# A change to a kernel

A Trainium2 kernel in Tile for eight cores. Each change is traced through the code before it is run; then its result is given, and at the end why.

## The inputs

From the reference program:

~~~python
D_MODEL = 1024
BATCH = 1
SEQ = 1024
DEPTH = 1
D_MIX = 2 * D_MODEL
GLA_HEADS = 4
GLA_DV = D_MIX // 2
GLA_DK = GLA_DV // 2
GLA_HEAD_K = GLA_DK // GLA_HEADS
GLA_HEAD_V = GLA_DV // GLA_HEADS
GLA_GATE_RANK = 16
GLA_GATE_TAU = 16.0
GLA_CHUNK = 64
SSD_DINNER = D_MIX - GLA_DV
SSD_HEADDIM = 64
SSD_HEADS = SSD_DINNER // SSD_HEADDIM
SSD_GROUPS = 2
SSD_HPG = SSD_HEADS // SSD_GROUPS
SSD_STATE = 64
SSD_CONV = 4
SSD_CHUNK = 64
SSD_CONV_DIM = SSD_DINNER + 2 * SSD_GROUPS * SSD_STATE
IN_SIZES = (GLA_DK, GLA_DK, GLA_DV, GLA_DV, GLA_GATE_RANK, SSD_DINNER, SSD_CONV_DIM, SSD_HEADS)
D_IN_PROJ = GLA_DK * 2 + GLA_DV * 2 + GLA_GATE_RANK + SSD_DINNER + SSD_CONV_DIM + SSD_HEADS
MEM_LEN = 256
MEM_HEADS = 4
MEM_HEAD_DIM = D_MODEL // MEM_HEADS
PEER_HEADS = 8
PEER_N_KEYS = 128
PEER_EXPERTS = PEER_N_KEYS * PEER_N_KEYS
PEER_KEY_DIM = 128
PEER_HALF = PEER_KEY_DIM // 2
PEER_TOPK = 16
PEER_BLOCK = 64
DEEPNORM_ALPHA = (2.0 * DEPTH) ** 0.25
LN_EPS = 1e-5
~~~

The reference program's inputs, by name, type and shape, before any split over the cores:

~~~text
x: bfloat16 [1, 1024, 1024]
mem: bfloat16 [1, 256, 1024]
w_in: bfloat16 [1, 1024, 5408]
gla_wg2: bfloat16 [1, 16, 512]
gla_bg: bfloat16 [1, 512]
gla_norm_g: bfloat16 [1, 256]
ssd_conv_w: bfloat16 [1, 4, 1280]
ssd_conv_b: bfloat16 [1, 1280]
ssd_dt_bias: bfloat16 [1, 16]
ssd_a_log: bfloat16 [1, 16]
ssd_d: bfloat16 [1, 16]
ssd_norm_g: bfloat16 [1, 1024]
w_out: bfloat16 [1, 2048, 1024]
ln1_g: bfloat16 [1, 1024]
ln1_b: bfloat16 [1, 1024]
ca_wq: bfloat16 [1, 1024, 1024]
ca_wk: bfloat16 [1, 1024, 1024]
ca_wv: bfloat16 [1, 1024, 1024]
ca_wo: bfloat16 [1, 1024, 1024]
ln2_g: bfloat16 [1, 1024]
ln2_b: bfloat16 [1, 1024]
peer_wq: bfloat16 [1, 1024, 1024]
peer_keys: bfloat16 [1, 2, 128, 64]
peer_u: bfloat16 [1, 16384, 1024]
peer_v: bfloat16 [1, 16384, 1024]
ln3_g: bfloat16 [1, 1024]
ln3_b: bfloat16 [1, 1024]
~~~

## The kernel

This version passes the check below. Parts that the changes do not touch are left out, as marked.

~~~python
import concourse.bass as bass
import concourse.tile as tile
from concourse import mybir
from concourse.kernels.custom_comms.mesh import tile_mesh_einops_device
F32 = mybir.dt.float32
BF = mybir.dt.bfloat16
HF = mybir.dt.float16
U32 = mybir.dt.uint32
I32 = mybir.dt.int32
AF = mybir.ActivationFunctionType
OP = mybir.AluOpType
AX = mybir.AxisListType
RG = [list(range(8))]
ALL8 = ("core_a", "core_b", "hbm")
ALPHA = 2.0 ** 0.25
_DBG = None
def input_shard_spec():
    return {
        "peer_u": (None, ALL8, None),
        "peer_v": (None, ALL8, None),
        "ca_wk": (None, None, ALL8),
        "ca_wv": (None, None, ALL8),
    }
def kernel(tc, ins, outs):
    nc = tc.nc
    V, A, T, P, SP = nc.vector, nc.scalar, nc.tensor, nc.gpsimd, nc.sync
# ... lines 27 to 31 left out
    def dbg(n, ap):
        if _DBG is not None:
            _DBG(tc, n, ap)
    def bc(ap, shape):
        return ap.broadcast_to(shape)
    with tc.sbuf_pool(name="main", bufs=1) as mp, tc.psum_pool(name="ps", bufs=8) as pp:
        def psum(shape=(128, 512), dt=F32):
            return pp.tile(list(shape), dt, name="pb", tag="pb")
        def big(n, shape, dt, tag):
            return mp.tile(list(shape), dt, name=n, tag=tag)
        dif = mp.tile([128, 128], F32, name="dif")
        P.iota(dif[:], pattern=[[1, 128]], base=0, channel_multiplier=-1, allow_small_or_imprecise_dtypes=True)
        identb = mp.tile([128, 128], BF, name="identb")
        identh = mp.tile([128, 128], HF, name="identh")
        V.tensor_single_scalar(identb[:], dif[:], 0.0, op=OP.is_equal)
        V.tensor_single_scalar(identh[:], dif[:], 0.0, op=OP.is_equal)
        Ub = mp.tile([128, 128], BF, name="Ub")
        V.tensor_single_scalar(Ub[:], dif[:], 0.0, op=OP.is_ge)
        Lst = mp.tile([128, 128], F32, name="Lst")
        V.tensor_single_scalar(Lst[:], dif[:], 0.0, op=OP.is_lt)
        onesf = mp.tile([128, 128], F32, name="onesf")
        V.memset(onesf[:], 1.0)
        onesb = mp.tile([128, 128], BF, name="onesb")
# ... lines 55 to 59 left out
        prow = mp.tile([12, 128], BF, name="prow")
        hrow = mp.tile([1, 6], BF, name="hrow")
        wg2 = mp.tile([16, 128], BF, name="wg2")
        A.dma_start(out=hrow[:, 0:2], in_=ins["ssd_dt_bias"][0:1, bass.ds(pidA * 2, 2)])
        A.dma_start(out=hrow[:, 2:4], in_=ins["ssd_a_log"][0:1, bass.ds(pidA * 2, 2)])
        A.dma_start(out=hrow[:, 4:6], in_=ins["ssd_d"][0:1, bass.ds(pidA * 2, 2)])
        A.dma_start(out=prow[0:1, :], in_=ins["gla_bg"][0:1, bass.ds((pidA // 2) * 128, 128)])
        A.dma_start(out=wg2[:], in_=ins["gla_wg2"][0, :, bass.ds((pidA // 2) * 128, 128)])
        A.dma_start(out=prow[1:2, :], in_=ins["gla_norm_g"][0:1, bass.ds((pidA % 2) * 128, 128)])
        A.dma_start(out=prow[2:3, :], in_=ins["ssd_conv_b"][0:1, bass.ds(pidA * 128, 128)])
        A.dma_start(out=prow[4:8, :], in_=ins["ssd_conv_w"][0, :, bass.ds(pidA * 128, 128)])
        A.dma_start(out=prow[3:4, :].rearrange("p (b c) -> p b c", b=2), in_=ins["ssd_conv_b"][0:1, 1024:1280].rearrange("o (b g c) -> o b g c", b=2, g=2)[:, :, bass.ds(pidA // 4, 1), :].rearrange("o b g c -> o b (g c)"))
# ... lines 72 to 75 left out
        def mt(n, shape, dt, tag=None):
            return pm.tile(list(shape), dt, name=n, tag=tag or n)
        W = mt("W", [128, 8, 786], BF)
# ... lines 79 to 81 left out
        def ldw(c0, n, off):
            SP.dma_start(out=W[:, :, c0:c0 + n], in_=win[:, :, bass.ds(off, n)])
# ... lines 84 to 96 left out
        dskf = mt("dskf", [128, 1], F32)
        nbg = mt("nbg", [128, 1], F32)
        keys = mp.tile([128, 2, 64], BF, name="keys")
        SP.dma_start(out=keys[:], in_=ins["peer_keys"][0].rearrange("s k d -> k s d"))
        lrow = mp.tile([40, 128], BF, name="lrow")
        for j, nme in enumerate(["ln1_g", "ln1_b", "ln2_g", "ln2_b", "ssd_norm_g"]):
            SP.dma_start(out=lrow[8 * j:8 * j + 8, :], in_=ins[nme][0].rearrange("(k p) -> k p", p=128))
        lnpf = mp.tile([128, 5, 8], F32, name="lnpf")
        memt = mp.tile([128, 2, 1024], BF, name="memt", tag="ust")
        SP.dma_start(out=memt[:], in_=ins["mem"][0].rearrange("(n p) d -> p n d", p=128))
        wkv = mp.tile([128, 2, 8, 128], BF, name="wkv", tag="ust2")
# ... lines 108 to 112 left out
        xown = mp.tile([128, 1024], BF, name="xown")
# ... lines 114 to 148 left out
        def projT(c0, n, M=128, W=W):
            ps_ = psum()
            for k in range(8):
                T.matmul(ps_[:M, :], lhsT=W[:, k, c0:c0 + M], rhs=xT[:, k, 512 * n:512 * (n + 1)], start=(k == 0), stop=(k == 7))
            return ps_
        preX = mt("preX", [128, 1027], HF)
# ... lines 155 to 159 left out
        p1 = projT(oX, 1)
        A.activation(preX[:, 515:1027], p1[:], AF.Copy)
        pg = psum([16, 8, 128], HF)
        for i in range(8):
            T.transpose(pg[:, i, :], gl[:, i, :], identh[:])
        glT = mt("glT", [16, 8, 128], HF)
        V.tensor_copy(glT[:], pg[:])
# ... lines 167 to 169 left out
        for n in range(2):
            pz = psum()
            T.matmul(pz[:], lhsT=wg2[:], rhs=glT[:, 4 * n:4 * n + 4, :], start=True, stop=True)
            A.activation(spl[:, 4 * n:4 * n + 4, :], pz[:].rearrange("p (a b) -> p a b", a=4), AF.Softplus, scale=-1.0, bias=nbg[:, 0:1])
        msk = mt("msk", [128, 8, 128], BF)
# ... lines 175 to 178 left out
        for n in range(2):
            cs = slice(4 * n, 4 * n + 4)
            V.tensor_tensor_scan(bcum[:, cs].rearrange("p a b -> p (a b)"), msk[:, cs].rearrange("p a b -> p (a b)"), spl[:, cs].rearrange("p a b -> p (a b)"), 0.0, op0=OP.mult, op1=OP.add)
            V.tensor_tensor(out=bm[:, cs], in0=bcum[:, cs], in1=bc(bcum[:, cs, 63:64], [128, 4, 128]), op=OP.subtract)
            V.tensor_scalar(bm[:, cs], bm[:, cs], 1280.0, -1280.0, op0=OP.min, op1=OP.max)
        ea = mt("ea", [128, 2], F32)
        A.activation(ea[:], hpf[:, 2:4], AF.Exp)
        av = mt("av", [128, 8, 2], F32)
        V.scalar_tensor_tensor(av[:], dt[:], -1.0, bc(ea[:].unsqueeze(1), [128, 8, 2]), op0=OP.mult, op1=OP.mult)
        ah = mt("ah", [128, 2, 8, 2], BF)
        V.tensor_copy(ah[:, 0], av[:])
        V.tensor_tensor(out=ah[:, 1], in0=av[:], in1=ah[:, 0], op=OP.subtract)
        E1 = mt("E1", [128, 8, 128], F32)
        E2 = mt("E2", [128, 8, 128], F32)
        for n in range(2):
            cs = slice(4 * n, 4 * n + 4)
            A.activation(E2[:, cs], bm[:, cs], AF.Exp, scale=1.0 / 16)
            A.activation(E1[:, cs], bm[:, cs], AF.Exp, scale=-1.0 / 16)
        em = mt("em", [128, 3, 8], F32)
        A.activation(em[:, 2, :], bm[:, :, 127], AF.Exp, scale=-1.0 / 16)
        A.activation(em[:, 0, :], bcum[:, :, 63], AF.Exp, scale=-1.0 / 16)
        A.activation(em[:, 1, :], bcum[:, :, 127], AF.Exp, scale=-1.0 / 16)
        for n in range(2):
            p2 = projT(oB, n)
            V.tensor_copy(preB[:, 3 + 512 * n:3 + 512 * (n + 1)], p2[:])
        dg = mt("dg", [128, 8, 128], BF)
        for j in range(8):
            V.tensor_scalar_mul(dg[:, j, :], identb[:], prf[:, 4 + j:5 + j])
        prv = psum([128, 2, 16])
        T.matmul(prv[:, 0, :], lhsT=Lst[:], rhs=av[:].rearrange("p a b -> p (a b)"), start=True, stop=True)
        T.matmul(prv[:, 1, :], lhsT=onesf[:], rhs=av[:].rearrange("p a b -> p (a b)"), start=True, stop=True)
        prvs = mt("prvs", [128, 2, 16], F32)
        V.tensor_copy(prvs[:], prv[:])
        cumf = mt("cumf", [128, 16], F32)
        V.tensor_tensor(out=cumf[:], in0=prvs[:, 1, :], in1=prvs[:, 0, :], op=OP.subtract)
        erv = mt("erv", [128, 2, 8, 2], F32)
        A.activation(erv[:].rearrange("p a b c -> p a (b c)"), prvs[:], AF.Exp)
        dtd = mt("dtd", [128, 8, 2], F32)
        V.tensor_tensor(out=dtd[:], in0=dt[:], in1=erv[:, 0], op=OP.mult)
        cd = erv[:, 1]
        Lm = mt("Lm", [128, 8, 2, 128], HF)
        Ld = mp.tile([128, 2, 4, 128], F32, name="Ld", tag="recv")
        ecum = mt("ecum", [128, 8, 128], HF)
        for c2 in range(4):
            pl = psum([128, 2, 2, 128])
            for m in range(4):
                c, h = 2 * c2 + m // 2, m % 2
                for q in range(2):
                    T.matmul(pl[:, m // 2, h, :], lhsT=bc(ah[:, q, c, h:h + 1], [128, 128]), rhs=Ub[:], start=(q == 0), stop=(q == 1))
            for m in range(4):
                V.tensor_scalar(Ld[:, c2 % 2, m, :], pl[:, m // 2, m % 2, :], cumf[:, 4 * c2 + m:4 * c2 + m + 1], 0.0, op0=OP.subtract, op1=OP.min)
            for h in range(2):
                hs = slice(64 * h, 64 * h + 64)
                A.activation(ecum[hs, 2 * c2:2 * c2 + 2, :], pl[hs, :, h, :], AF.Exp)
            lex = A.activation(Lm[:, 2 * c2:2 * c2 + 2].rearrange("p a b t -> p (a b) t"), Ld[:, c2 % 2], AF.Exp)
        qt = mt("qt", [128, 8, 128], BF)
        kt = mt("kt", [128, 8, 128], BF)
        for n in range(2):
            pk = projT(oK, n)
            V.tensor_tensor(out=kt[:, 4 * n:4 * n + 4, :].rearrange("p a b -> p (a b)"), in0=pk[:], in1=E2[:, 4 * n:4 * n + 4, :].rearrange("p a b -> p (a b)"), op=OP.mult)
        for n in range(2):
            pq = projT(oQ, n)
            V.scalar_tensor_tensor(qt[:, 4 * n:4 * n + 4, :].rearrange("p a b -> p (a b)"), pq[:], 128.0 ** -0.5, E1[:, 4 * n:4 * n + 4, :].rearrange("p a b -> p (a b)"), op0=OP.mult, op1=OP.mult)
        xc = mt("xc", [128, 1024], HF)
        Bt = mt("Bt", [64, 1024], HF)
        Ct = mt("Ct", [64, 1024], HF)
        for n in range(2):
            sl = slice(512 * n, 512 * (n + 1))
            p2 = psum()
            for j in range(4):
                T.matmul(p2[:], lhsT=dg[:, 4 + j, :], rhs=preB[:, 512 * n + j:512 * n + j + 512], start=(j == 0), stop=(j == 3))
            with tc.issue_after(lex.ins):
                A.activation(Bt[:, sl], p2[0:64, :], AF.Silu, bias=prf[0:64, 3:4])
                A.activation(Ct[:, sl], p2[64:128, :], AF.Silu, bias=prf[64:128, 3:4])
        for n in range(2):
            sl = slice(512 * n, 512 * (n + 1))
            p1 = psum()
            for j in range(4):
                T.matmul(p1[:], lhsT=dg[:, j, :], rhs=preX[:, 512 * n + j:512 * n + j + 512], start=(j == 0), stop=(j == 3))
            with tc.issue_after(lex.ins):
                A.activation(xc[:, sl], p1[:], AF.Silu, bias=prf[:, 2:3])
        sr = mt("sr", [128, 1024], HF)
        sz = mt("sz", [128, 1024], HF)
        def gate_proj(c0, dst, W=W):
            for n in range(2):
                pz_ = projT(c0, n, W=W)
                with tc.issue_after(lex.ins):
                    A.activation(dst[:, 512 * n:512 * (n + 1)], pz_[:], AF.Silu)
        pkt = psum([128, 8, 128], BF)
        for c in range(8):
            T.transpose(pkt[:, c, :], kt[:, c, :], identb[:])
        ktT = mt("ktT", [128, 8, 128], BF, tag="preX")
        V.tensor_copy(ktT[:], pkt[:])
        U2 = mt("U2", [128, 8, 128], F32, tag="bcum")
        for n in range(2):
            pu = psum([128, 4, 128])
            for m in range(4):
                c = 4 * n + m
                T.matmul(pu[:, m, :], lhsT=ktT[:, c, :], rhs=vt[:, c, :], start=True, stop=True)
            V.tensor_tensor(out=U2[:, 4 * n:4 * n + 4, :], in0=pu[:], in1=bc(em[:, 2, 4 * n:4 * n + 4].unsqueeze(2), [128, 4, 128]), op=OP.mult)
        Pm = mt("Pm", [128, 8, 128], HF)
        for n in range(2):
            psx = psum([128, 4, 128])
            for m in range(4):
                c = 4 * n + m
                T.matmul(psx[:, m, :], lhsT=kt[:, c, :], rhs=qt[:, c, :], start=True, stop=True)
            V.tensor_tensor(out=Pm[:, 4 * n:4 * n + 4, :], in0=psx[:], in1=bc(Ub[:].unsqueeze(1), [128, 4, 128]), op=OP.mult)
        pbt = psum([128, 8, 64], HF)
        for c in range(8):
            T.transpose(pbt[:, c, :], Bt[:, 128 * c:128 * (c + 1)], identh[0:64, 0:64])
        BT = mt("BT", [128, 8, 64], HF)
        A.activation(BT[:], pbt[:], AF.Copy)
        pxt = psum([128, 8, 2, 64], HF)
        for c in range(8):
            T.transpose(pxt[:, c].rearrange("p a b -> p (a b)"), xc[:, 128 * c:128 * (c + 1)], identh[:])
        xdt = mt("xdt", [128, 8, 2, 64], HF, tag="preB")
        xdd = mt("xdd", [128, 8, 2, 64], HF)
        V.tensor_tensor(out=xdd[:], in0=pxt[:], in1=bc(dtd[:].unsqueeze(3), [128, 8, 2, 64]), op=OP.mult)
        V.tensor_tensor(out=xdt[:], in0=pxt[:], in1=bc(dt[:].unsqueeze(3), [128, 8, 2, 64]), op=OP.mult)
        pH = [psum([64, 4, 128]) for _ in range(2)]
        for c in range(7):
            T.matmul(pH[c // 4][:, c % 4, :], lhsT=BT[:, c, :], rhs=xdd[:, c].rearrange("p a b -> p (a b)"), start=True, stop=True)
        CBm = mt("CBm", [128, 8, 128], HF, tag="dg")
        Sc = mt("Sc", [128, 8, 2, 128], HF, tag="spl")
        for n in range(2):
            pc = psum([128, 4, 128])
            for m in range(4):
                c = 4 * n + m
                T.matmul(pc[:, m, :], lhsT=Bt[:, 128 * c:128 * (c + 1)], rhs=Ct[:, 128 * c:128 * (c + 1)], start=True, stop=True)
            V.tensor_tensor(out=CBm[:, 4 * n:4 * n + 4], in0=pc[:], in1=bc(Ub[:].unsqueeze(1), [128, 4, 128]), op=OP.mult)
            V.tensor_tensor(out=Sc[:, 4 * n:4 * n + 4], in0=bc(CBm[:, 4 * n:4 * n + 4].unsqueeze(2), [128, 4, 2, 128]), in1=Lm[:, 4 * n:4 * n + 4], op=OP.mult)
        gate_proj(oR, sr)
        gate_proj(0, sz, Wz)
        Hs = mt("Hs", [64, 8, 128], F32, tag="E2")
        H16 = mt("H16", [64, 8, 128], HF)
        Sst = mt("Sst", [128, 8, 128], F32, tag="bm")
        S16 = mt("S16", [128, 8, 128], HF)
        for c in range(1, 8):
            if c == 1:
                st = U2[:, 0, :]
            else:
                prev = U2[:, 0, :] if c == 2 else Sst[:, c - 1, :]
                V.scalar_tensor_tensor(Sst[:, c, :], prev, em[:, 1, c - 1:c], U2[:, c - 1, :], op0=OP.mult, op1=OP.add)
                st = Sst[:, c, :]
            A.activation(S16[:, c, :], st, AF.Copy, scale=em[:, 0, c:c + 1])
        send = send32[:].rearrange("p a b -> p (a b)").bitcast(HF).rearrange("p (a b) -> p a b", a=8)
        sq = mt("sq", [128, 1024], BF, tag="msk")
        for n in range(2):
            po = psum([128, 4, 128])
            for m in range(4):
                c = 4 * n + m
                T.matmul(po[:, m, :], lhsT=vt[:, c, :], rhs=Pm[:, c, :], start=True, stop=(c == 0))
                if c > 0:
                    T.matmul(po[:, m, :], lhsT=S16[:, c, :], rhs=qt[:, c, :], start=False, stop=True)
            A.activation(sq[:, 512 * n:512 * (n + 1)], po[:].rearrange("p a b -> p (a b)"), AF.Square)
            V.scalar_tensor_tensor(send[:, 4 * n:4 * n + 4, 0:128], po[:], prf[:, 1:2], sr[:, 512 * n:512 * (n + 1)].rearrange("p (a b) -> p a b", a=4), op0=OP.mult, op1=OP.mult)
        for c in range(1, 8):
            u = pH[(c - 1) // 4][:, (c - 1) % 4, :]
            if c == 1:
                V.tensor_copy(Hs[:, 1, :], u)
            else:
                for h in range(2):
                    V.scalar_tensor_tensor(Hs[:, c, 64 * h:64 * h + 64], Hs[:, c - 1, 64 * h:64 * h + 64], cd[0:64, c - 1, h:h + 1], u[:, 64 * h:64 * h + 64], op0=OP.mult, op1=OP.add)
            A.activation(H16[:, c, :], Hs[:, c, :], AF.Copy)
        for n in range(2):
            pss = psum([128, 4, 128])
            T.matmul(pss[:].rearrange("p a b -> p (a b)"), lhsT=onesb[:], rhs=sq[:, 512 * n:512 * (n + 1)], start=True, stop=True)
            A.activation(send32[:, 4 * n:4 * n + 4, 128:256], pss[:], AF.Copy)
        for n in range(2):
            py = psum([128, 4, 128])
            for m in range(4):
                c = 4 * n + m
                for h in range(2):
                    T.matmul(py[64 * h:64 * h + 64, m, :], lhsT=xdt[:, c, h, :], rhs=Sc[:, c, h, :], start=True, stop=True)
            yo = psum([128, 4, 128])
            for m in range(4):
                c = 4 * n + m
                if c == 0:
                    continue
                T.matmul(yo[:, m, :], lhsT=H16[:, c, :], rhs=Ct[:, 128 * c:128 * (c + 1)], start=True, stop=True)
            t1 = mt("t1_%d" % n, [128, 4, 128], F32, tag="E1")
            if n == 0:
                V.memset(t1[:, 0, :], 0.0)
            m0 = 1 if n == 0 else 0
            V.tensor_tensor(out=t1[:, m0:, :], in0=yo[:, m0:, :], in1=ecum[:, 4 * n + m0:4 * n + 4, :], op=OP.mult)
            V.scalar_tensor_tensor(t1[:].rearrange("p a b -> p (a b)"), xc[:, 512 * n:512 * (n + 1)], dskf[:, 0:1], t1[:].rearrange("p a b -> p (a b)"), op0=OP.mult, op1=OP.add)
            V.tensor_tensor(out=t1[:], in0=py[:], in1=t1[:], op=OP.add)
            V.tensor_tensor(out=send[:, 4 * n:4 * n + 4, 128:256], in0=t1[:], in1=sz[:, 512 * n:512 * (n + 1)].rearrange("p (a b) -> p a b", a=4), op=OP.mult)
        rv32 = mp.tile([128, 8, 256], F32, name="recv", tag="recv")
        recv = rv32[:].rearrange("p a b -> p (a b)").bitcast(HF).rearrange("p (a b) -> p a b", a=8)
        tile_mesh_einops_device(tc, rv32[:], send32[:], rearrange="R p S f -> S p R f", replica_groups=RG)
        dbg("send", send32[:])
        pint = mp.tile([128, 1], I32, name="pint")
        pin = P.memset(pint[:], 0)
        tc.keep_in_program_order(pin)
        memT = mp.tile([128, 8, 256], BF, name="memT", tag="memT")
        for n in range(2):
            pmm = psum([128, 8, 128], BF)
            for k in range(8):
                T.transpose(pmm[:, k, :], memt[:, n, 128 * k:128 * (k + 1)], identb[:])
            A.activation(memT[:, :, 128 * n:128 * (n + 1)], pmm[:], AF.Copy)
        pkv = psum()
        for k in range(8):
            T.matmul(pkv[:, 0:256], lhsT=wkv[:, 0, k, :], rhs=memT[:, k, :], start=(k == 0), stop=(k == 7))
        for n in range(2):
            for k in range(8):
                T.matmul(pkv[:, 256 + 128 * n:384 + 128 * n], lhsT=memT[:, k, 128 * n:128 * (n + 1)], rhs=wkv[:, 1, k, :], start=(k == 0), stop=(k == 7))
        kvs = mp.tile([128, 512], HF, name="kvs", tag="kvs")
        V.tensor_copy(kvs[:], pkv[:])
        kva = mp.tile([128, 8, 512], HF, name="kva", tag="T2")
        with tc.issue_after(pin.ins):
            tile_mesh_einops_device(tc, kva[:], kvs[:], repeat="R p f -> S p R f", replica_groups=RG, stream="kv")
        pky = psum([128, 128], BF)
        T.transpose(pky[:], keys[:].rearrange("p a b -> p (a b)"), identb[:])
        keyT = mp.tile([128, 128], BF, name="keyT")
        V.tensor_copy(keyT[:], pky[:])
        plr = psum([128, 40], BF)
        T.transpose(plr[:], lrow[:], identb[0:40, 0:40])
        V.tensor_copy(lnpf[:].rearrange("p a b -> p (a b)"), plr[:])
        pm_cm.__exit__(None, None, None)
        p2_cm = tc.sbuf_pool(name="p2", bufs=1, reuse_waits="tile")
        p2 = p2_cm.__enter__()
        uTs = []
        p2_u = []
        for n in range(16):
            p2_u.append(p2.tile([128, 8, 128], BF, name="uT%d" % n, tag="uv%d" % n))
            SP.dma_start(out=p2_u[n][:].rearrange("p k d -> p (k d)"), in_=ins["peer_u"][0, 128 * n:128 * (n + 1), :])
        def emit_ut(n):
            pt = psum([128, 8, 128], BF)
            for k in range(8):
                T.transpose(pt[:, k, :], p2_u[n][:, k, :], identb[:])
            uTs.append(p2_u[n])
            return n, pt
        def emit_ue(np_, dve=False):
            n, pt = np_
            if dve:
                return V.tensor_copy(p2_u[n][:], pt[:])
            return A.activation(p2_u[n][:], pt[:], AF.Copy)
        eps = p2.tile([128, 2], F32, name="eps")
        V.memset(eps[:, 0:1], 1e-5)
        V.memset(eps[:, 1:2], 1e-6)
        dum = p2.tile([128, 1], F32, name="dum")
        def preload(fn):
            return A.activation(dum[:], eps[:, 0:1], fn)
        lnb = []
        def load_lnb(nme, tag):
            t_ = p2.tile([128, 2, 1024], BF, name="lnb" + nme, tag=tag)
            for m, sfx in enumerate(["_g", "_b"]):
                SP.dma_start(out=t_[:, m, :], in_=bc(ins[nme + sfx][0:1, :], [128, 1024]))
            lnb.append(t_)
        load_lnb("ln1", "lnb0")
        iki = p2.tile([128, 128], I32, name="iki")
        P.iota(iki[:], pattern=[[1, 128]], base=0, channel_multiplier=0)
        us_ = [emit_ut(n) for n in range(6)]
        pwarm = psum()
        for n in range(10):
            T.matmul(pwarm[:], lhsT=identb[:], rhs=wout[:, n, 0:512], start=True, stop=True)
        for n in range(6):
            ue = emit_ue(us_[n], dve=n % 2 == 1)
            if n % 2:
                last_v = ue
            else:
                last_a = ue
        ss = p2.tile([128, 4, 128], F32, name="ss", tag="ss")
        Fg = p2.tile([128, 2, 8, 128], HF, name="Fg", tag="Fg")
        sy = p2.tile([128, 8, 128], BF, name="sy", tag="sy")
        rs2 = p2.tile([128, 2, 128], F32, name="rs2")
        yg = p2.tile([128, 8, 128], HF, name="yg", tag="yg")
        rvp = rv32[:].rearrange("p (a two) b -> p a two b", two=2)
        py2 = psum([128, 2, 128])
        with tc.issue_after(last_a.ins):
            pl_ = preload(AF.Abs_reciprocal_sqrt)
        P.tensor_tensor(out=yg[:], in0=recv[:, :, 128:256], in1=bc(lnpf[:, 4, :].unsqueeze(2), [128, 8, 128]), op=OP.mult)
        with tc.issue_after(last_v.ins):
            V.tensor_tensor(out=ss[:], in0=rvp[:, :, 0, 128:256], in1=rvp[:, :, 1, 128:256], op=OP.add)
        with tc.issue_after(pl_.ins):
            A.activation(sy[:], recv[:, :, 128:256], AF.Square)
            A.activation(ss[:], ss[:], AF.Abs_reciprocal_sqrt, scale=1.0 / 256, bias=eps[:, 1:2])
# ... lines 457 to 459 left out
        for hf in range(2):
            sl = slice(4 * hf, 4 * hf + 4)
            V.tensor_tensor(out=Fg[:, 0, sl].rearrange("p (a two) b -> p a two b", two=2), in0=recv[:, sl, 0:128].rearrange("p (a two) b -> p a two b", two=2), in1=bc(ss[:, 2 * hf:2 * hf + 2].unsqueeze(2), [128, 2, 2, 128]), op=OP.mult)
        A.activation(rs2[:], py2[:], AF.Abs_reciprocal_sqrt, scale=1.0 / 512, bias=eps[:, 1:2])
        V.tensor_tensor(out=Fg[:, 1].rearrange("p (a four) b -> p a four b", four=4), in0=yg[:].rearrange("p (a four) b -> p a four b", four=4), in1=bc(rs2[:].unsqueeze(2), [128, 2, 4, 128]), op=OP.mult)
        pre = p2.tile([128, 1024], F32, name="pre", tag="pre")
        def layer_norm_z(pr, zout, rows=slice(0, 128), nm=""):
            n = rows.stop - rows.start
            nch = 2 if nm == "3" else 4
            cw = 1024 // nch
            st = p2.tile([128, 4, 6], F32, name="st" + nm, tag="st")
            mv = p2.tile([128, 2], F32, name="mv" + nm, tag="mv")
            for j in range(nch):
                V.bn_stats(st[rows, j, :], pr[rows, cw * j:cw * (j + 1)])
            V.bn_aggr(mv[rows, :], st[rows, 0:nch, :].rearrange("p a b -> p (a b)"))
            rd = p2.tile([128, 1], F32, name="rd" + nm, tag="rd")
            A.activation(rd[rows, :], mv[rows, 1:2], AF.Abs_reciprocal_sqrt, bias=eps[rows, 0:1])
            for c in ([slice(0, 1024)] if nm == "3" else [slice(0, 512), slice(512, 1024)]):
                V.tensor_scalar(zout[rows, c], pr[rows, c], mv[rows, 0:1], rd[rows, 0:1], op0=OP.subtract, op1=OP.mult)
        def mm_rows(lhs, rhs, nk, resid, dst):
            cols = [slice(0, 512), slice(512, 768), slice(768, 1024)]
            pms = [psum([128, c.stop - c.start]) for c in cols]
            for k0 in range(0, nk, 8):
                for c, pmx in zip(cols, pms):
                    for k in range(k0, k0 + 8):
                        T.matmul(pmx[:], lhsT=lhs(k), rhs=rhs[:, k, c], start=(k == 0), stop=(k == nk - 1))
                    if k0 + 8 == nk:
                        V.scalar_tensor_tensor(dst[:, c], resid[:, c], ALPHA, pmx[:], op0=OP.mult, op1=OP.add)
        def transp_gb(z, j, dst):
            pts = [psum([128, 4, 128], HF) for _ in range(2)]
            for k in range(8):
                T.transpose(pts[k // 4][:, k % 4, :], z[:, 128 * k:128 * (k + 1)], identh[:])
            for k in range(4):
                lv = V.tensor_scalar(dst[:, k, :], pts[0][:, k, :], lnpf[:, j, k:k + 1], lnpf[:, j + 1, k:k + 1], op0=OP.mult, op1=OP.add)
            for k in range(4, 8):
                la = A.activation(dst[:, k, :], pts[1][:, k - 4, :], AF.Identity, scale=lnpf[:, j, k:k + 1], bias=lnpf[:, j + 1, k:k + 1])
            return lv, la
        mm_rows(lambda k: Fg[:, k // 8, k % 8, :], wout, 16, xown, pre)
        us_ = [emit_ut(n) for n in range(6, 9)]
        z1 = p2.tile([128, 1024], HF, name="z1", tag="z")
        layer_norm_z(pre, z1, nm="1")
        hT = p2.tile([128, 8, 128], HF, name="h1T", tag="hT")
        lv, la = transp_gb(z1, 0, hT)
        with tc.issue_after(la.ins):
            preload(AF.Exp)
            emit_ue(us_[0])
        with tc.issue_after(lv.ins):
            emit_ue(us_[1], True)
            emit_ue(us_[2], True)
        h1 = p2.tile([128, 1024], F32, name="h1", tag="h1")
        P.tensor_tensor(out=h1[:], in0=z1[:], in1=lnb[0][:, 0, :], op=OP.mult)
        P.tensor_tensor(out=h1[:], in0=h1[:], in1=lnb[0][:, 1, :], op=OP.add)
        dbg("h1", h1[:])
        qT = p2.tile([128, 8, 128], HF, name="qT", tag="qT")
        for n in range(2):
            pq = psum([128, 4, 128])
            for m in range(4):
                for k in range(8):
                    T.matmul(pq[:, m, :], lhsT=wq[:, k, 512 * n + 128 * m:512 * n + 128 * (m + 1)], rhs=hT[:, k, :], start=(k == 0), stop=(k == 7))
            A.activation(qT[:, 4 * n:4 * n + 2, :], pq[:, 0:2, :], AF.Copy, scale=-1.0 / 16)
            V.tensor_scalar_mul(qT[:, 4 * n + 2:4 * n + 4, :], pq[:, 2:4, :], -1.0 / 16)
        sm = p2.tile([128, 4, 4], F32, name="sm")
        pr = p2.tile([128, 4, 256], HF, name="pr", tag="pre")
        ph = p2.tile([128, 4, 256], HF, name="ph", tag="sy")
        pscs = []
        for h in range(4):
            psc = psum([128, 256])
            for j in range(2):
                T.matmul(psc[:], lhsT=qT[:, 2 * h + j, :], rhs=kva[:, 2 * h + j, 0:256], start=(j == 0), stop=(j == 1))
            pscs.append(psc)
        for h in range(4):
            V.tensor_reduce(out=sm[:, 0, h:h + 1], in_=pscs[h][:], axis=AX.X, op=OP.min)
            ex = A.activation(pr[:, h, :], pscs[h][:], AF.Exp, scale=-1.0, bias=sm[:, 0, h:h + 1], accum_out=sm[:, 2, h:h + 1])
        us_ = [emit_ut(n) for n in range(9, 12)]
        with tc.issue_after(ex.ins):
            preload(AF.Abs_reciprocal_sqrt)
            emit_ue(us_[0])
        ppT = psum([128, 4, 2, 128], HF)
        pT = p2.tile([128, 4, 2, 128], HF, name="pT", tag="yg")
        for h in range(4):
            V.reciprocal(sm[:, 3, h:h + 1], sm[:, 2, h:h + 1])
            V.tensor_scalar_mul(ph[:, h, :], pr[:, h, :], sm[:, 3, h:h + 1])
        for h in range(4):
            for m in range(2):
                T.transpose(ppT[:, h, m, :], ph[:, h, 128 * m:128 * (m + 1)], identh[:])
            if h % 2:
                pc_ = V.tensor_copy(pT[:, h - 1:h + 1], ppT[:, h - 1:h + 1])
        oT = p2.tile([128, 8, 128], HF, name="oT", tag="qT")
        for n in range(2):
            po = psum([128, 4, 128])
            for m4 in range(4):
                s = 4 * n + m4
                for m in range(2):
                    T.matmul(po[:, m4, :], lhsT=kva[:, s, 256 + 128 * m:384 + 128 * m], rhs=pT[:, s // 2, m, :], start=(m == 0), stop=(m == 1))
            A.activation(oT[:, 4 * n:4 * n + 2, :], po[:, 0:2, :], AF.Copy)
            lc = V.tensor_copy(oT[:, 4 * n + 2:4 * n + 4, :], po[:, 2:4, :])
        with tc.issue_after(lc.ins):
            emit_ue(us_[1], True)
            emit_ue(us_[2], True)
        pre2 = p2.tile([128, 1024], F32, name="pre2", tag="pre")
        mm_rows(lambda k: oT[:, k, :], wo, 8, h1, pre2)
        us_ = [emit_ut(n) for n in range(12, 15)]
        z2 = p2.tile([128, 1024], HF, name="z2", tag="z")
        layer_norm_z(pre2, z2, nm="2")
        h2T = p2.tile([128, 8, 128], HF, name="h2T", tag="hT")
        lv, la = transp_gb(z2, 2, h2T)
        with tc.issue_after(la.ins):
            emit_ue(us_[0])
            emit_ue(us_[1])
        with tc.issue_after(lv.ins):
            emit_ue(us_[2], True)
        h2a = big("h2a", [128, 2, 8, 4, 128], HF, "T2")
        for kh in range(2):
            tile_mesh_einops_device(tc, h2a[:, kh].rearrange("p r k t -> p r (k t)"), h2T[:, 4 * kh:4 * kh + 4].rearrange("p k t -> p (k t)"), repeat="R p f -> S p R f", replica_groups=RG, stream=("h2", "g0")[kh])
        load_lnb("ln2", "pre")
        h2 = p2.tile([128, 1024], F32, name="h2", tag="h1")
        P.tensor_tensor(out=h2[:], in0=z2[:], in1=lnb[1][:, 0, :], op=OP.mult)
        P.tensor_tensor(out=h2[:], in0=h2[:], in1=lnb[1][:, 1, :], op=OP.add)
        dbg("h2", h2[:])
        us_ = emit_ut(15)
        emit_ue(us_, True)
        q3 = p2.tile([128, 8, 128], HF, name="q3", tag="qT")
        for n in range(2):
            pq = psum([128, 4, 128])
            for m in range(4):
                for k in range(8):
                    T.matmul(pq[:, m, :], lhsT=wq[:, 8 + k, 512 * n + 128 * m:512 * n + 128 * (m + 1)], rhs=h2T[:, k, :], start=(k == 0), stop=(k == 7))
            A.activation(q3[:, 4 * n:4 * n + 2, :], pq[:, 0:2, :], AF.Copy)
            V.tensor_copy(q3[:, 4 * n + 2:4 * n + 4, :], pq[:, 2:4, :])
        sc = mp.tile([128, 16, 128], F32, name="sc", tag="recv")
        scu = sc[:].rearrange("p (h two) k -> p h two k", two=2).bitcast(I32)
        def emit_scores(hp_):
            psx = psum([128, 4, 128])
            p_ = hp_ % 2
            for m in range(4):
                h = 4 * (hp_ // 2) + m
                sl_ = T.matmul(psx[:, m, :], lhsT=q3[64 * p_:64 * p_ + 64, h, :], rhs=keyT[64 * p_:64 * p_ + 64, :], start=True, stop=True)
            V.scalar_tensor_tensor(scu[:, 4 * (hp_ // 2):4 * (hp_ // 2) + 4, p_, :], psx[:].bitcast(I32), -128, bc(iki[:].unsqueeze(1), [128, 4, 128]), op0=OP.bitwise_and, op1=OP.bitwise_or)
            return sl_
        emit_scores(0)
        emit_scores(1)
        iof = mp.tile([128, 128, 16], BF, name="iof", tag="memT")
        with tc.issue_after(pin.ins):
            P.iota(iof[:], pattern=[[1, 128], [0, 16]], base=0, channel_multiplier=0, allow_small_or_imprecise_dtypes=True)
        vvs = []
        act = big("act", [128, 16, 8, 128], BF, "T3")
        def act_mm(pa, a, n, kh):
            for k in range(4 * kh, 4 * kh + 4):
                mm = T.matmul(pa[:], lhsT=uTs[a][:, k, :], rhs=h2a[:, kh, 4 * n:4 * n + 4, k % 4, :], start=(k == 0), stop=(k == 7))
            return mm
        def act_out(pa, a, n):
            A.activation(act[:, a, 4 * n:4 * n + 4, :], pa[:], AF.Gelu)
            if n == 1:
                vt_ = p2.tile([128, 1024], BF, name="v%d" % a, tag="uv%d" % a)
                SP.dma_start(out=vt_[:], in_=ins["peer_v"][0, 128 * a:128 * (a + 1), :])
                vvs.append(vt_)
        def emit_act_half(a, n):
            pa = psum([128, 4, 128])
            act_mm(pa, a, n, 0)
            mm = act_mm(pa, a, n, 1)
            act_out(pa, a, n)
            return mm
        def emit_act(a):
            emit_act_half(a, 0)
            return emit_act_half(a, 1)
        NA = 11
        pas = [psum([128, 4, 128]) for _ in range(4)]
        for kh in range(2):
            for i, pa in enumerate(pas):
                mm = act_mm(pa, i // 2, i % 2, kh)
                if kh == 0 and i == 0:
                    with tc.issue_after(mm.ins):
                        emit_scores(2)
                        emit_scores(3)
# ... lines 634 to 637 left out
        m16 = p2.tile([128, 16, 16], F32, name="m16")
        for j in [h_ * 8 + 2 * m_ + p_ for h_ in range(2) for p_ in range(2) for m_ in range(4)]:
            s2 = p2.tile([128, 128], F32, name="scr", tag="scr%d" % (j % 2))
# ... lines 641 to 643 left out
        cand = p2.tile([128, 8, 7, 16], F32, name="cand", tag="Fg")
        mv_ = m16[:].rearrange("p (h two) k -> p h two k", two=2)
        V.tensor_tensor(out=cand[:, :, 0:4, :], in0=bc(mv_[:, :, 0, 0:4].unsqueeze(3), [128, 8, 4, 16]), in1=bc(mv_[:, :, 1, :].unsqueeze(2), [128, 8, 4, 16]), op=OP.add)
        V.tensor_tensor(out=cand[:, :, 4:7, :], in0=bc(mv_[:, :, 0, :].unsqueeze(2), [128, 8, 3, 16]), in1=bc(mv_[:, :, 1, 0:3].unsqueeze(3), [128, 8, 3, 16]), op=OP.add)
# ... lines 648 to 650 left out
        ixu = p2.tile([128, 16, 16], I32, name="ixu")
# ... lines 652 to 656 left out
        best = p2.tile([128, 8, 16], F32, name="best")
        for h in range(8):
            cf = cand[:, h].rearrange("p a b -> p (a b)")
            s2 = p2.tile([128, 128], F32, name="scr", tag="scr%d" % (h % 2))
# ... lines 661 to 663 left out
        ga = p2.tile([128, 8, 16], F32, name="ga")
        V.tensor_tensor(out=ga[:], in0=best[:], in1=bc(best[:, :, 0:1], [128, 8, 16]), op=OP.subtract)
        A.activation(ga[:], ga[:], AF.Exp)
        gs_ = p2.tile([128, 8], F32, name="gsum")
        V.tensor_reduce(out=gs_[:], in_=ga[:], axis=AX.X, op=OP.add)
        V.reciprocal(gs_[:], gs_[:])
        pk = p2.tile([128, 4, 128], HF, name="pk")
        V.tensor_tensor(out=pk[:, 3, :].rearrange("p (a b) -> p a b", a=8), in0=ga[:], in1=bc(gs_[:].unsqueeze(2), [128, 8, 16]), op=OP.mult)
        ci = p2.tile([128, 2, 8, 16], I32, name="ci")
        V.tensor_scalar(ci[:, 0], best[:].bitcast(I32), 127, 4, op0=OP.bitwise_and, op1=OP.logical_shift_right)
        V.tensor_single_scalar(ci[:, 1], best[:].bitcast(I32), 15, op=OP.bitwise_and)
        cf_ = p2.tile([128, 6, 8, 16], F32, name="cfl", tag="ss")
        V.tensor_copy(cf_[:, 0:2], ci[:])
        hi, lo = cf_[:, 0], cf_[:, 1]
        V.tensor_tensor(out=cf_[:, 2], in0=lo, in1=hi, op=OP.subtract)
        V.scalar_tensor_tensor(cf_[:, 3], hi, 4.0, cf_[:, 2], op0=OP.is_ge, op1=OP.mult)
        V.tensor_scalar(cf_[:, 4], hi, 4.0, -4.0, op0=OP.is_ge, op1=OP.mult)
        rk = p2.tile([128, 2, 8, 16], BF, name="rk")
        V.tensor_tensor(out=rk[:, 0], in0=hi, in1=cf_[:, 3], op=OP.add)
        V.tensor_tensor(out=cf_[:, 5], in0=lo, in1=cf_[:, 4], op=OP.add)
        V.tensor_tensor(out=rk[:, 1], in0=cf_[:, 5], in1=cf_[:, 3], op=OP.subtract)
        ir = p2.tile([128, 16, 16], BF, name="ir")
        P.iota(ir[:], pattern=[[1, 16], [0, 16]], base=0, channel_multiplier=0, allow_small_or_imprecise_dtypes=True)
        pkf = p2.tile([128, 2, 8, 16], BF, name="pkf")
        for s in range(2):
            eq = p2.tile([128, 8, 16, 16], BF, name="eq", tag="pre")
# ... lines 690 to 694 left out
        i2i = p2.tile([128, 3, 128], U32, name="i2i")
# ... lines 696 to 706 left out
        pkT = p2.tile([128, 4, 128], HF, name="pkT")
# ... lines 708 to 711 left out
        def emit_oh(q):
            tq = slice(16 * q, 16 * (q + 1))
            oh = ohs[:, q % 2]
            V.tensor_tensor(out=oh[:, 0], in0=iof[:], in1=bc(pkT[:, 0, tq].unsqueeze(1), [128, 128, 16]), op=OP.is_equal)
            o8 = (p2 if q % 2 else mp).tile([128, 24, 16], BF, name="o8", tag="o8" if q % 2 else "kvs")
            V.tensor_tensor(out=o8[:, 0:8, :], in0=iof[:, 0:8, :], in1=bc(pkT[:, 1, tq].unsqueeze(1), [128, 8, 16]), op=OP.is_equal)
            V.tensor_tensor(out=o8[:, 0:8, :], in0=o8[:, 0:8, :], in1=bc(pkT[:, 3, tq].unsqueeze(1), [128, 8, 16]), op=OP.mult)
            V.tensor_tensor(out=o8[:, 8:24, :], in0=iof[:, 0:16, :], in1=bc(pkT[:, 2, tq].unsqueeze(1), [128, 16, 16]), op=OP.is_equal)
            (P if q in (1, 3, 5) else V).tensor_tensor(out=oh[:, 1].rearrange("p (a b) t -> p a b t", a=8), in0=bc(o8[:, 0:8, :].unsqueeze(2), [128, 8, 16, 16]), in1=bc(o8[:, 8:24, :].unsqueeze(1), [128, 8, 16, 16]), op=OP.mult)
            return oh
        GA = (3, 3)
        def emit_g(q, fill):
            oh = emit_oh(q)
            gs = (p2 if q % 3 == 2 else mp).tile([128, 128, 16], BF, name="gs", tag=("ust", "ust2", "lnb1")[q % 3])
# ... lines 726 to 737 left out
        bki = p2.tile([64, 64], I32, name="bki")
        P.iota(bki[:], pattern=[[1, 64]], base=64, channel_multiplier=-1)
        blk = p2.tile([64, 64], F32, name="blk")
# ... lines 741 to 743 left out
        h2q = p2.tile([64, 256], F32, name="h2q", tag="hT")
        lnq = p2.tile([64, 2, 256], BF, name="lnq", tag="qT")
# ... lines 746 to 749 left out
        lnb3 = p2.tile([128, 2, 1024], BF, name="lnb3", tag="lnb0")
        for m, sfx in enumerate(["_g", "_b"]):
            SP.dma_start(out=lnb3[:, m, :], in_=bc(ins["ln3" + sfx][0:1, :], [128, 1024]))
        ff = p2.tile([128, 1024], BF, name="ff")
        def emit_mm2(q):
            w = (mp if q % 2 else p2).tile([128, 16, 8, 16], BF, name="w", tag="recv" if q % 2 else "w")
            for c in ([slice(0, 12), slice(12, 16)] if q == 0 else [slice(0, 16)]):
                V.tensor_tensor(out=w[:, c], in0=act[:, c, :, 16 * q:16 * (q + 1)], in1=t45[:, q].rearrange("p r (a t) -> p a r t", a=16)[:, c], op=OP.mult)
            part = p2.tile([128, 1024], BF, name="part", tag="yg" if q % 2 else "Fg")
# ... lines 759 to 776 left out
            if q in (1, 3, 5):
                rows = slice(16 * (q - 1), 16 * (q + 1))
                emit_out(emit_ln3(emit_pr3(rows), rows), rows, mp.tile([32, 8, 1024], BF, name="fo", tag="T2"), "out")
        def emit_pr3(rows):
            pr3 = p2.tile([128, 1024], F32, name="pr3", tag="pre")
            pr6[:] = [V.scalar_tensor_tensor(pr3[rows, :], h2[rows, :], ALPHA, ff[rows, :], op0=OP.mult, op1=OP.add)]
            return pr3
        def emit_ln3(pr3, rows):
            z3 = p2.tile([128, 1024], HF, name="z3", tag="z")
            layer_norm_z(pr3, z3, rows, nm="3")
            ho = p2.tile([128, 1024], BF, name="ho", tag="sy")
            V.tensor_tensor(out=z3[rows, :], in0=z3[rows, :], in1=lnb3[rows, 0, :], op=OP.mult)
            return z3, ho
        def emit_out(zh, rows, fo, stream):
            z3, ho = zh
            V.tensor_tensor(out=ho[rows, :], in0=z3[rows, :], in1=lnb3[rows, 1, :], op=OP.add)
            tile_mesh_einops_device(tc, fo[:], ho[rows, :], repeat="R p f -> S p R f", replica_groups=RG, stream=stream)
            SP.dma_start(out=outs[0][0].rearrange("(s t) d -> t s d", s=8)[rows, :, :], in_=fo[:])
        def emit_last(part, pre6):
            ffq = p2.tile([64, 256], BF, name="ffq", tag="scr0")
            tile_mesh_einops_device(tc, ffq[:], part[:], reduce="R (S t) (j n) -> S (j t) n", op=OP.add, sizes={"t": 16, "j": 4}, replica_groups=RG, stream="rs")
            fo67 = mp.tile([48, 8, 1024], BF, name="fo67", tag="T1")
            ho6 = emit_ln3(pre6, slice(96, 112))
            tq = p2.tile([64, 2, 256], F32, name="tq", tag="ss")
            pre3, zg = tq[:, 0], tq[:, 1]
            V.scalar_tensor_tensor(pre3, h2q[:], ALPHA, ffq[:], op0=OP.mult, op1=OP.add)
            sq = p2.tile([64, 16], F32, name="sq", tag="scr1")
# ... lines 804 to 814 left out
            hq = p2.tile([64, 256], BF, name="hq", tag="o8")
# ... lines 816 to 833 left out
~~~

## The check

Each version is built for the chip and then run in the instruction-level simulator with its race detector on. The run must end, and the outputs must be finite and agree with the reference within bounds. A version can fail by a data race, a semaphore race, a deadlock, NaN or inf, wrong values, a read of memory that it has not written, or a refusal by the build. The simulator fills memory that was never written with NaN and refuses most reads of bytes that still belong to an earlier tile. Tile gives a tile its slot at its first write; tiles of one tag take their slots in the order in which the code first writes them, while other ready work may be reordered; a deadlock over slots is found when the kernel is built.

## Change 1, to the kernel above

~~~diff
--- before.py
+++ after.py
@@ -218,7 +218,7 @@
         cd = erv[:, 1]
         Lm = mt("Lm", [128, 8, 2, 128], HF)
         Ld = mp.tile([128, 2, 4, 128], F32, name="Ld", tag="recv")
-        ecum = mt("ecum", [128, 8, 128], HF)
+        ecum = mt("ecum", [64, 2, 8, 128], HF)
         for c2 in range(4):
             pl = psum([128, 2, 2, 128])
             for m in range(4):
@@ -228,8 +228,7 @@
             for m in range(4):
                 V.tensor_scalar(Ld[:, c2 % 2, m, :], pl[:, m // 2, m % 2, :], cumf[:, 4 * c2 + m:4 * c2 + m + 1], 0.0, op0=OP.subtract, op1=OP.min)
             for h in range(2):
-                hs = slice(64 * h, 64 * h + 64)
-                A.activation(ecum[hs, 2 * c2:2 * c2 + 2, :], pl[hs, :, h, :], AF.Exp)
+                A.activation(ecum[:, h, 2 * c2:2 * c2 + 2, :], pl[0:64, :, h, :], AF.Exp)
             lex = A.activation(Lm[:, 2 * c2:2 * c2 + 2].rearrange("p a b t -> p (a b) t"), Ld[:, c2 % 2], AF.Exp)
         qt = mt("qt", [128, 8, 128], BF)
         kt = mt("kt", [128, 8, 128], BF)
@@ -257,8 +256,14 @@
                 T.matmul(p1[:], lhsT=dg[:, j, :], rhs=preX[:, 512 * n + j:512 * n + j + 512], start=(j == 0), stop=(j == 3))
             with tc.issue_after(lex.ins):
                 A.activation(xc[:, sl], p1[:], AF.Silu, bias=prf[:, 2:3])
+        Cte = mt("Cte", [64, 2, 1024], HF, tag="E1")
+        for n in range(2):
+            sl = slice(512 * n, 512 * (n + 1))
+            for h in range(2):
+                P.tensor_tensor(out=Cte[:, h, sl], in0=Ct[:, sl], in1=ecum[:, h, 4 * n:4 * n + 4].rearrange("p a b -> p (a b)"), op=OP.mult)
+        dgD = mt("dgD", [128, 128], HF)
+        V.tensor_scalar_mul(dgD[:], identh[:], dskf[:, 0:1])
         sr = mt("sr", [128, 1024], HF)
-        sz = mt("sz", [128, 1024], HF)
         def gate_proj(c0, dst, W=W):
             for n in range(2):
                 pz_ = projT(c0, n, W=W)
@@ -307,6 +312,7 @@
                 T.matmul(pc[:, m, :], lhsT=Bt[:, 128 * c:128 * (c + 1)], rhs=Ct[:, 128 * c:128 * (c + 1)], start=True, stop=True)
             V.tensor_tensor(out=CBm[:, 4 * n:4 * n + 4], in0=pc[:], in1=bc(Ub[:].unsqueeze(1), [128, 4, 128]), op=OP.mult)
             V.tensor_tensor(out=Sc[:, 4 * n:4 * n + 4], in0=bc(CBm[:, 4 * n:4 * n + 4].unsqueeze(2), [128, 4, 2, 128]), in1=Lm[:, 4 * n:4 * n + 4], op=OP.mult)
+        sz = mt("sz", [128, 1024], HF, tag="preX")
         gate_proj(oR, sr)
         gate_proj(0, sz, Wz)
         Hs = mt("Hs", [64, 8, 128], F32, tag="E2")
@@ -346,24 +352,19 @@
             A.activation(send32[:, 4 * n:4 * n + 4, 128:256], pss[:], AF.Copy)
         for n in range(2):
             py = psum([128, 4, 128])
+            pyf = py[:].rearrange("p a b -> p (a b)")
+            T.matmul(pyf, lhsT=dgD[0:64, :], rhs=xc[0:64, 512 * n:512 * (n + 1)], start=True, stop=False)
             for m in range(4):
                 c = 4 * n + m
                 for h in range(2):
-                    T.matmul(py[64 * h:64 * h + 64, m, :], lhsT=xdt[:, c, h, :], rhs=Sc[:, c, h, :], start=True, stop=True)
-            yo = psum([128, 4, 128])
+                    T.matmul(py[64 * h:64 * h + 64, m, :], lhsT=xdt[:, c, h, :], rhs=Sc[:, c, h, :], start=False, stop=False)
             for m in range(4):
                 c = 4 * n + m
-                if c == 0:
-                    continue
-                T.matmul(yo[:, m, :], lhsT=H16[:, c, :], rhs=Ct[:, 128 * c:128 * (c + 1)], start=True, stop=True)
-            t1 = mt("t1_%d" % n, [128, 4, 128], F32, tag="E1")
-            if n == 0:
-                V.memset(t1[:, 0, :], 0.0)
-            m0 = 1 if n == 0 else 0
-            V.tensor_tensor(out=t1[:, m0:, :], in0=yo[:, m0:, :], in1=ecum[:, 4 * n + m0:4 * n + 4, :], op=OP.mult)
-            V.scalar_tensor_tensor(t1[:].rearrange("p a b -> p (a b)"), xc[:, 512 * n:512 * (n + 1)], dskf[:, 0:1], t1[:].rearrange("p a b -> p (a b)"), op0=OP.mult, op1=OP.add)
-            V.tensor_tensor(out=t1[:], in0=py[:], in1=t1[:], op=OP.add)
-            V.tensor_tensor(out=send[:, 4 * n:4 * n + 4, 128:256], in0=t1[:], in1=sz[:, 512 * n:512 * (n + 1)].rearrange("p (a b) -> p a b", a=4), op=OP.mult)
+                for h in range(2):
+                    if c > 0:
+                        T.matmul(py[64 * h:64 * h + 64, m, :], lhsT=H16[:, c, 64 * h:64 * h + 64], rhs=Cte[:, h, 128 * c:128 * (c + 1)], start=False, stop=False)
+            T.matmul(pyf, lhsT=dgD[64:128, :], rhs=xc[64:128, 512 * n:512 * (n + 1)], start=False, stop=True)
+            V.tensor_tensor(out=send[:, 4 * n:4 * n + 4, 128:256], in0=py[:], in1=sz[:, 512 * n:512 * (n + 1)].rearrange("p (a b) -> p a b", a=4), op=OP.mult)
         rv32 = mp.tile([128, 8, 256], F32, name="recv", tag="recv")
         recv = rv32[:].rearrange("p a b -> p (a b)").bitcast(HF).rearrange("p (a b) -> p a b", a=8)
         tile_mesh_einops_device(tc, rv32[:], send32[:], rearrange="R p S f -> S p R f", replica_groups=RG)
@@ -429,11 +430,11 @@
         load_lnb("ln1", "lnb0")
         iki = p2.tile([128, 128], I32, name="iki")
         P.iota(iki[:], pattern=[[1, 128]], base=0, channel_multiplier=0)
-        us_ = [emit_ut(n) for n in range(6)]
+        us_ = [emit_ut(n) for n in range(4)]
         pwarm = psum()
         for n in range(10):
             T.matmul(pwarm[:], lhsT=identb[:], rhs=wout[:, n, 0:512], start=True, stop=True)
-        for n in range(6):
+        for n in range(4):
             ue = emit_ue(us_[n], dve=n % 2 == 1)
             if n % 2:
                 last_v = ue
@@ -495,7 +496,7 @@
                 la = A.activation(dst[:, k, :], pts[1][:, k - 4, :], AF.Identity, scale=lnpf[:, j, k:k + 1], bias=lnpf[:, j + 1, k:k + 1])
             return lv, la
         mm_rows(lambda k: Fg[:, k // 8, k % 8, :], wout, 16, xown, pre)
-        us_ = [emit_ut(n) for n in range(6, 9)]
+        us_ = [emit_ut(n) for n in range(4, 8)]
         z1 = p2.tile([128, 1024], HF, name="z1", tag="z")
         layer_norm_z(pre, z1, nm="1")
         hT = p2.tile([128, 8, 128], HF, name="h1T", tag="hT")
@@ -503,6 +504,7 @@
         with tc.issue_after(la.ins):
             preload(AF.Exp)
             emit_ue(us_[0])
+            emit_ue(us_[3])
         with tc.issue_after(lv.ins):
             emit_ue(us_[1], True)
             emit_ue(us_[2], True)
@@ -530,7 +532,7 @@
         for h in range(4):
             V.tensor_reduce(out=sm[:, 0, h:h + 1], in_=pscs[h][:], axis=AX.X, op=OP.min)
             ex = A.activation(pr[:, h, :], pscs[h][:], AF.Exp, scale=-1.0, bias=sm[:, 0, h:h + 1], accum_out=sm[:, 2, h:h + 1])
-        us_ = [emit_ut(n) for n in range(9, 12)]
+        us_ = [emit_ut(n) for n in range(8, 11)]
         with tc.issue_after(ex.ins):
             preload(AF.Abs_reciprocal_sqrt)
             emit_ue(us_[0])
@@ -558,7 +560,7 @@
             emit_ue(us_[2], True)
         pre2 = p2.tile([128, 1024], F32, name="pre2", tag="pre")
         mm_rows(lambda k: oT[:, k, :], wo, 8, h1, pre2)
-        us_ = [emit_ut(n) for n in range(12, 15)]
+        us_ = [emit_ut(n) for n in range(11, 15)]
         z2 = p2.tile([128, 1024], HF, name="z2", tag="z")
         layer_norm_z(pre2, z2, nm="2")
         h2T = p2.tile([128, 8, 128], HF, name="h2T", tag="hT")
@@ -568,6 +570,7 @@
             emit_ue(us_[1])
         with tc.issue_after(lv.ins):
             emit_ue(us_[2], True)
+            emit_ue(us_[3], True)
         h2a = big("h2a", [128, 2, 8, 4, 128], HF, "T2")
         for kh in range(2):
             tile_mesh_einops_device(tc, h2a[:, kh].rearrange("p r k t -> p r (k t)"), h2T[:, 4 * kh:4 * kh + 4].rearrange("p k t -> p (k t)"), repeat="R p f -> S p R f", replica_groups=RG, stream=("h2", "g0")[kh])
~~~

### Trace

1. Hunks in order.
 - `ecum` goes from `[128, 8, 128]` to `[64, 2, 8, 128]` HF, with head as a free dimension. Its writer reads `pl[0:64, :, h, :]`.
 - New `Cte` (tag `E1`) is written by GpSimd. New `dgD` is written by VectorE. `sz` loses its own slot.
 - `sz` is declared later with tag `preX`.
 - The `py` loop changes: a `dgD[0:64]` matmul with start, then `xdt` and `H16` matmuls without start, then a `dgD[64:128]` matmul. `yo` and `t1` go.
 - `emit_ut` batches go from 6, 3, 3, 3, 1 to 4, 4, 3, 4, 1, with two added `emit_ue` calls.

2. `ecum` values. `pl[:, m // 2, h, :]` comes from `lhsT=bc(ah[:, q, c, h:h + 1], [128, 128])`. All 128 stationary columns are equal, so every output partition holds the same cumulative row for head h. Reading `pl[0:64, :, h, :]` for both heads gives the numbers that partitions 64–127 gave for h=1. At c2=0 chunks 0–1 are written, at c2=1 chunks 2–3, at c2=3 chunks 6–7, for both h. All `[64, 2, 8, 128]` elements are written before `Cte` reads them. VectorE also reads `pl`, in the same bank. Tile serializes two engines on one bank within a tensor, as it did for the old activation.

3. `Cte` indices. For n=0, h=0, `Ct[:, 0:512]` is multiplied by `ecum[:, 0, 0:4]`, flattened to 512. For n=1, h=1, `Ct[:, 512:1024]` meets `ecum[:, 1, 4:8]`. All operands start at partition 0, are 64 partitions high and lie in SBUF, which GpSimd may access. The old form was ecum · (H16ᵀ · Ct). Scaling columns of `Ct` per head first gives the same sum, because the factor depends only on t and h.

4. Slot `E1`. The old tile takes 8·128·4 = 4096 bytes per partition, and `Cte` takes 2·1024·2 = 4096. The last reader of E1 is the `qt` `scalar_tensor_tensor`, emitted earlier in the code. `t1_0` and `t1_1`, the later users of the tag, are removed. Does any wait go missing with `t1`? Its chain was yo → t1 → send. `send` now reads `py` directly, and that dependency is tracked. The GpSimd multiply feeds `H16`·`Cte`, then `send`, then the mesh, so the mesh cannot go ahead of it. This closes without a cycle.

5. `dgD`. Who writes `dskf` before `V.tensor_scalar_mul(dgD[:], identh[:], dskf[:, 0:1])`? No printed line from the `bcum` loop to this point writes it, and the old kernel's first printed read was in the `t1` step with no printed write between. Its writer is therefore in a left-out part above. `dgD` is diagonal in HF, so D is rounded to fp16, which is small against the other fp16 operands.

6. Slot `preX`. The sequence is `preX` (2054 bytes), `ktT` (2048), `sz` (2048). `preX` is last read by the `xc` convolution, and `ktT` by the `pu` matmuls. `gate_proj(0, sz, Wz)` writes `sz` after all of these in the code. No read of `preX` or `ktT` follows. The slot wait points only to earlier work, so no deadlock arises. Space: ecum +2048, sz −2048, dgD +256. The growth is small and the total cannot be formed from the printed lines.

7. The written-bits of `py`. For n=0 the first matmul writes `pyf`, all 128 partitions and 512 columns, with `start=True`. Columns 0–63 of `dgD[0:64]` are diagonal and the rest zero, so partitions 0–63 get D·x and 64–127 get 0. All bits of the bank are then set. `xdt` for c=0..3 and both h adds into `py[64h:64h+64, m]`. `H16` for c=1..3 adds, with c=0 skipped because H16 chunk 0 is never written. The last matmul adds D·x for partitions 64–127. For n=1, c=4..7 all have `H16` terms. The arithmetic equals the old yo·ecum + D·x + py. Nothing else starts a group in this bank, since `py` has its own slot.

8. Row tiles in the `py` bank. The row tile comes from the operands' start partition and height in SBUF. The order on TensorE for n=0 ends:
 - `H16[:, 3, 0:64]` × `Cte[:, 0, 384:512]`: rows 0–63, output partitions 0–63;
 - `H16[:, 3, 64:128]` × `Cte[:, 1, 384:512]`: rows 0–63, output partitions 64–127;
 - `dgD[64:128, :]` × `xc[64:128, 0:512]`: rows 64–127, output partitions 0–127, all 512 columns.
 
 Can the last one run while an `H16` matmul is still writing? They use disjoint rows of the array, so no shared sub-array holds the later one back. The Trainium skill's TensorE page shows matmuls on different row groups running concurrently, about 4 ns apart. Start and end in program order does not exclude overlap. `xc` and `dgD` were ready long before, so no operand wait intervenes. The inputs come from ScalarE and VectorE, and neither produces anything between these two matmuls.

9. Is there an ordering from Tile? Both are TensorE instructions on one tensor, and such a pair gets queue order only, which suffices except across row tiles. No semaphore is placed between them. The Trainium skill's PSUM page says different row tiles cannot access one bank at the same time and that software must synchronise them. It reports error 1004 at four or more fp32 columns per matmul, measured for row tiles of one tiling mode. Here the `H16` tile is 64×64 and the `dgD` tile 64×128, so the measured case is not exactly this one. The skill does not say whether a change of tile shape drains the array, so this stays partly open. For n=1 the same pair occurs at c=7.

10. Other pairs in `py`. `dgD[0:64]` followed by `xdt` (rows 0–127) shares rows 0–63. `xdt` followed by `H16` shares rows 0–63. The two `H16` heads are column tiles on disjoint partitions. From n=0 to n=1 the bank changes. In the old kernel `py` held only K=128 matmuls and `yo` only rows 0–63, and `emit_scores` gives each row half its own `psx`. The hazard is new with this hunk.

11. Batches of `emit_ut`. The ranges 0–3, 4–7, 8–10, 11–14 and 15 cover sixteen. Each is evacuated: for 4–7, `us_[0]` and `us_[3]` on ScalarE and `us_[1]`, `us_[2]` on VectorE; for 11–14 two each. `last_a` is n=2 and `last_v` is n=3, both set. PSUM: `mm_rows` takes 3 tiles, four `pt` make 7, and `pts` makes 9 against 8 slots. The second `pts` waits for a `pms` tile, freed by the `scalar_tensor_tensor` into `dst`. Layer norm already needs that, so it frees before `pts` is written. The waits of `emit_ue` on `la`/`lv` come after, and no cycle forms. The left-out lines near `py2` are untouched.

12. Weighing. Values, bits, slots and shapes close. The one open fault is the final `dgD[64:128, :]` matmul against the preceding `H16` matmuls: one bank, all quadrants, disjoint row tiles, queue order only. It would be met at n=0 before any output is sent. The differing tile shapes leave room for a pass. The forecast is a PSUM bank conflict between two TensorE writes.

Verdict before the run: it fails with a data race (chance of passing: 42 in 100).

### Result

The version failed with a data race.

~~~text
concourse.bass_interp.WorkerRaceCondition: Worker process crashed during simulation: 1 (exit code 1), 2 (exit code 1), 3 (exit code 1), 4 (exit code 1), 5 (exit code 1), 6 (exit code 1), 7 (exit code 1), 8 (exit code 1)
Worker 1 raised bass_rust.PsumBankConflict: PSUM bank conflict (core 0): PE WRITE(pb_806) and the earlier PE WRITE(pb_806) both use PSUM bank 4, partitions 0-31, and nothing orders them: the earlier instruction is PE instruction #716 and engine PE is only synchronized with PE instructions through #710. PSUM collision: two Tensor Engine matmuls from different row tiles (stationary operands at SBUF partitions 0 and 64, tiling mode 64x128) write the same PSUM bank quadrant (partitions 0-127 and 0-127) without ordering. The PE array runs different row tiles of one tiling mode concurrently; on trn2 [cut]
Prior Instruction I-807 :  PE Matmult out=[dt.float32@pb_806_set:[[512, 128], [1, 512]]] in=[dt.float16@xc_577_set:[[1024, 64], [1, 512]], dt.float16@dgD_611_set:[[128, 64], [1, 128]]] start_tensor_calc=True stop_tensor_calc=False tile_size=(64, 128) tile_position=(0, 0) ldweights=False  layer=timed_kernel
Current Instruction I-822 :  PE Matmult out=[dt.float32@pb_806_set:[[512, 128], [1, 512]]] in=[dt.float16@xc_577_set+65536:[[1024, 64], [1, 512]], dt.float16@dgD_611_set+8192:[[128, 64], [1, 128]]] start_tensor_calc=False stop_tensor_calc=True tile_size=(64, 128) tile_position=(64, 0) ldweights=False  update:S[PE_88]+=16 layer=timed_kernel
Prior Instruction Traceback:
File "kernel.py", line 356, in kernel
T.matmul(pyf, lhsT=dgD[0:64, :], rhs=xc[0:64, 512 * n:512 * (n + 1)], start=True, stop=False)
~~~

## Why change 1 failed

Another version passed the same check. Against the failing version (the hunks that bear on the fault; 2 others are left out):

~~~diff
--- before.py
+++ after.py
@@ -262,7 +262,7 @@
             for h in range(2):
                 P.tensor_tensor(out=Cte[:, h, sl], in0=Ct[:, sl], in1=ecum[:, h, 4 * n:4 * n + 4].rearrange("p a b -> p (a b)"), op=OP.mult)
         dgD = mt("dgD", [128, 128], HF)
-        V.tensor_scalar_mul(dgD[:], identh[:], dskf[:, 0:1])
+        V.tensor_scalar(dgD[:], identh[:], dskf[:, 0:1], 0.5, op0=OP.mult, op1=OP.mult)
         sr = mt("sr", [128, 1024], HF)
         def gate_proj(c0, dst, W=W):
             for n in range(2):
@@ -353,7 +353,7 @@
         for n in range(2):
             py = psum([128, 4, 128])
             pyf = py[:].rearrange("p a b -> p (a b)")
-            T.matmul(pyf, lhsT=dgD[0:64, :], rhs=xc[0:64, 512 * n:512 * (n + 1)], start=True, stop=False)
+            T.matmul(pyf, lhsT=dgD[:], rhs=xc[:, 512 * n:512 * (n + 1)], start=True, stop=False)
             for m in range(4):
                 c = 4 * n + m
                 for h in range(2):
@@ -363,7 +363,7 @@
                 for h in range(2):
                     if c > 0:
                         T.matmul(py[64 * h:64 * h + 64, m, :], lhsT=H16[:, c, 64 * h:64 * h + 64], rhs=Cte[:, h, 128 * c:128 * (c + 1)], start=False, stop=False)
-            T.matmul(pyf, lhsT=dgD[64:128, :], rhs=xc[64:128, 512 * n:512 * (n + 1)], start=False, stop=True)
+            T.matmul(pyf, lhsT=dgD[:], rhs=xc[:, 512 * n:512 * (n + 1)], start=False, stop=True)
             V.tensor_tensor(out=send[:, 4 * n:4 * n + 4, 128:256], in0=py[:], in1=sz[:, 512 * n:512 * (n + 1)].rearrange("p (a b) -> p a b", a=4), op=OP.mult)
         rv32 = mp.tile([128, 8, 256], F32, name="recv", tag="recv")
         recv = rv32[:].rearrange("p a b -> p (a b)").bitcast(HF).rearrange("p (a b) -> p a b", a=8)
~~~

The message names two TensorE writes into `pb_806`, bank 4. The earlier is I-807, `T.matmul(pyf, lhsT=dgD[0:64, :], rhs=xc[0:64, ...], start=True, stop=False)`, at tile position (0, 0). The later is I-822, the matmul with `lhsT=dgD[64:128, :]`, at (64, 0). Both have tile size (64, 128), so they are two row tiles of one tiling mode, and both write partitions 0-127 of all 512 columns. Fourteen matmuls fit between ids 807 and 822: 8 `xdt` and 6 `H16` for n=0 (c=0 skipped). None of them orders the pair: PE is "only synchronized with PE instructions through #710", and the earlier write is #716.

The deciding rule is in the Trainium skill's PSUM page and in the message: different row tiles of one tiling mode may not write the same PSUM bank quadrant at the same time, and software must order them. Tile gives TensorE pairs queue order only.

The repair uses `lhsT=dgD[:]` with `xc[:, ...]` in both places, so both are full-height and no second row tile exists. Halving `dgD` by 0.5 keeps the sum at D·x. This cures the cause.

On a chip two unordered matmuls from different row tiles of one tiling mode that write the same PSUM bank quadrant are a real hazard, giving error 1004 or wrong sums. Whether the full-height `xdt` matmuls between would in fact separate I-807 and I-822 is not run.

The trace in hindsight. The forecast was right. Steps 8 and 9 decided it: row tiles on one bank with queue order only. The pair was partly wrong. Step 8 set I-822's matmul against the `H16` matmuls; the message pairs it with I-807, the first `dgD` matmul. Step 9's "so the measured case is not exactly this one" holds for `H16` at 64×64, but the two `dgD` matmuls share mode 64x128, which is the measured case. Step 10's "Other pairs in `py`" omits that pair. Step 12 repeats the `H16` pair as "the one open fault", and its "differing tile shapes leave room for a pass" does not apply to the two `dgD` matmuls, whose tile shapes are equal. The message does not settle whether `H16` against I-822 also conflicts. Step 5 rested on left-out lines for `dskf`. Step 11's finding that no cycle forms is borne out: a deadlock over slots is found when the kernel is built, and this version was built and reached the simulation.

To carry over. When a matmul is split into two row halves accumulating in one PSUM tile, compare every pair of matmuls on that bank, not just neighbours, for different row tiles of one tiling mode with only queue order between them.
